# A change to a kernel

A Trainium2 kernel in raw Bass. Each change is traced through the code before it is run; then its result is given, and at the end why.

## The inputs

From the reference program:

~~~python
D_MODEL = 1024
BATCH = 1
SEQ = 256
DEPTH = 1
GRID_W = 64
CTX_LEN = 256
FNET_DIM = 512
FNET_GROUPS = 4
FNET_GROUP_DIM = FNET_DIM // FNET_GROUPS
HG_DIM = 512
HG_HEADS = 4
HG_HEAD_DIM = HG_DIM // HG_HEADS
HG_CHUNK = 16
D_FF = 2816
CONV_K = 3
N_MOD = 6
EPS = 1e-6
OFF_FNET = 0
OFF_Q = OFF_FNET + FNET_DIM
OFF_FF = OFF_Q + HG_DIM
OFF_FB = OFF_FF + HG_DIM
OFF_I = OFF_FB + HG_DIM
OFF_G = OFF_I + HG_DIM
OFF_GA = OFF_G + HG_DIM
OFF_GB = OFF_GA + D_MODEL
IN_DIM = OFF_GB + D_MODEL
CHUNK = 64
N_PREV_CHUNKS = 8
BAND = N_PREV_CHUNKS + 1
D_MIX = D_MODEL
HEAD_DIM = 64
ATTN_WIDTH = D_MIX // 2
N_ATTN_HEADS = ATTN_WIDTH // HEAD_DIM
CONV_WIDTH = D_MIX // 4
POOL_WIDTH = D_MIX - ATTN_WIDTH - CONV_WIDTH
POOL_WINDOWS = (2, 4, 8, 16)
N_POOL_GROUPS = len(POOL_WINDOWS)
POOL_GROUP = POOL_WIDTH // N_POOL_GROUPS
REL_CLIP = 128
D_IN = 3 * ATTN_WIDTH + 3 * CONV_WIDTH + POOL_WIDTH
D_FF_2 = 4 * D_MODEL
NEG_INF = -1e30
_drawn_inputs = setup_inputs
def setup_inputs(seed=0):
    out = dict(first_inputs(seed))
    for name, value in second_inputs(seed + 1).items():
        if name != "x":
            out[name + "_2"] = value
    return out
def setup_inputs(seed=0):
    import zlib
    import numpy as np
    out = dict(_drawn_inputs(seed))
    spreads = {}
    factors = {'ctx': 8.0,
     'c_ctx': 8.0,
     'hg_lb': 8.0,
     'hg_onorm_g': 4.155,
     'ffn_conv_b': 7.899,
     'q_norm_g_2': 8.0,
     'k_norm_g_2': 8.0,
     'rel_bias_2': 6.403}
    for name, (base, spread) in spreads.items():
        noise = np.random.default_rng([zlib.crc32(name.encode()), seed]).standard_normal(out[name].shape)
        drawn = base * np.exp(spread * noise) if base else spread * noise
        out[name] = jnp.asarray(drawn.astype(out[name].dtype))
    for name, factor in factors.items():
        out[name] = (out[name] * factor).astype(out[name].dtype)
    return out
~~~

## The kernel

This version passes the check below. Parts that the changes do not touch are left out, as marked.

~~~python
import numpy as np
import concourse.bass as bass
from concourse import mybir
F32 = mybir.dt.float32
F32R = mybir.dt.float32r
U8 = mybir.dt.uint8
ALU = mybir.AluOpType
ACT = mybir.ActivationFunctionType
AX = mybir.AxisListType
P = 128
T = 256
D = 1024
KT = D // P
# ... lines 14 to 35 left out
def chunk_plan():
# ... lines 37 to 46 left out
    for i in range(22):
        plan.append(("ffn_up", i, 2048))
# ... lines 49 to 58 left out
def weight_tables():
    plan = chunk_plan()
    place = {(name, i): n for n, (name, i, _) in enumerate(plan)}
    split = [(name, i) for name, i, _ in plan if name not in ("ada_p", "ada_hi")]
    turn = {key: q for q, key in enumerate(split)}
    by_pool, by_dve, both = [], [], []
# ... lines 65 to 71 left out
    lo_marks = [[(who, int(at[q])) for who, by, at in (("lo_pool", by_pool, pool_at), ("lo_dve", by_dve, dve_at))
                 if by[q]] for q in range(len(split))]
    return plan, place, split, turn, by_pool, by_dve, both, lo_marks
def product_tables(split):
    ends, groups, claimed, emptied = {}, 0, {}, []
    for name, i in split:
        n = {"w_a": 2, "w_b": 2}.get(name, 1)
        if name == "w_in" and 2 <= i < 8 or (name, i) in (("w_out", 3), ("w_out_2", 3)):
            n = 2
        if (name, i) in (("ffn_down", 10), ("w_mlp2", 15)):
            n = 4
        groups += n
        ends[name, i] = groups
        if name == "w_in":
            e = ([("q_done", i + 1)] if i < 2 else [("f_sig", 2 * i - 3), ("f_sig", 2 * i - 2)] if i < 6 else
                 [("v_done", 2 * i - 11), ("v_done", 2 * i - 10)] if i < 8 else [("fu_done", i - 7)] if i < 10 else
                 [("sg_done", i - 9)] if i < 12 else [("ga_done", i - 11)] if i < 16 else [("gb_done", i - 15)])
        elif name in ("w_a", "w_b"):
            e = [(f"gate_{name[2]}", 2 * i + 1), (f"gate_{name[2]}", 2 * i + 2)]
        elif name in ("w_out", "w_out_2"):
            x = "x1" if name == "w_out" else "x3"
            e = [(x, 2 * i + 2)] if i < 3 else [(x, 7), (x, 8)]
        elif name == "ffn_up":
            e = [("conv", 16 * i + 16)]
        elif name == "w_in_2":
            e = [("proj", i + 1)] if i < 4 else [("val_2", 2 * i - 6)] if i < 6 else [("proj", i - 1)]
        elif name == "w_mlp1":
            e = [("relu", i + 1)]
        else:
            e = []
        claimed[name, i] = len(emptied)
        emptied += e
    return ends, claimed, emptied
MISC = [(f"c{n}", "c_silu", n + 1) for n in range(4)]
MISC += [("ada0", "shift_row", 1), ("colx", "rms_in", 1), ("ada1", "shift_row", 2), ("mod0", "mod", 3),
         ("mod1", "mod", 6), ("ada2", "shift_row", 3), ("ada3", "shift_row", 4), ("mod2", "mod", 9),
         ("mod3", "mod", 12), ("colc", "rms_in", 2), ("rowc", "h1_mul", 16)]
MISC += [(f"ctx_t{n}", "ktt", n + 1) for n in range(4)] + [(f"diag{n}", "diag_out", n + 1) for n in range(2)]
MISC += [(f"lev{n}", "lev_out", n + 1) for n in range(4)] + [(f"state{n}", "st_done", n + 1) for n in range(2)]
MISC += [(f"lev{n}", "lev_out", n + 1) for n in (4, 5)] + [(f"dft1{n}", "t1_done", 2 * n + 2) for n in range(2)]
MISC += [(f"lev{n}", "lev_out", n + 1) for n in range(6, 14)]
MISC += [(f"dft2{n}", "yf_fold", 2 * n + 2) for n in range(2)] + [(f"wide{n}", "wide_out", n + 1) for n in range(2)]
MISC += [(f"out{n}", "on_done", n + 1) for n in range(2)] + [("rdo_col", "rdo_rms", 1)]
MISC += [(f"rdo_row{n}", "rdo_gain", 2 * n + 2) for n in range(2)] + [("col1", "rms_x", 1)]
MISC2 = [("rows2", "rr_done", 2), ("qkc0", "qk_rms", 1), ("qkc1", "qk_rms", 2), ("qkc2", "qk_rms", 3),
         ("kn0", "k_norm", 1), ("qkc3", "qk_rms", 4), ("kn1", "k_norm", 2)]
MISC2 += [(f"sc{n}", "score", (4, 6, 8, 12, 14, 16)[n]) for n in range(6)]
MISC2 += [(f"pt{n}", "pt_done", n + 1) for n in range(6)] + [("pool", "pool_out", 2)]
MISC2 += [(f"av{n}", "mix_lo", n + 3) for n in range(2)] + [("col3", "rms_x", 2), ("rows3", "rr_done", 3)]
def misc_tables():
    where, before = {}, {}
    last = {}
    for n, (name, sem, value) in enumerate(MISC, 1):
        b = 3 + n % 5
        where[name], before[name] = b, last.get(b)
# ... lines 127 to 133 stand in the diff
        where[name], before[name] = b, last[b]
        last[b] = (sem, value)
    return where, before, acc1, [last[b] for b in (4, 5, 6, 7)]
SEMS = """vec_in c_in cctx_in ident_in x_in ctx_in raw0 raw1 raw2 raw3 ada_s0 ada_s1 ada_s2 ada_s3 ada_p0 ada_p1 ada_p2 stores
ones_set c2_silu lb_step lb_exp c_spread c_silu ada_dot ada_col shift_row shift_t mod sq_in sum_x sum_c col_in
rms_in rstd_in row_in h1_mul h1_hi h1_lo w_hi lo_pool lo_dve gemm q_done masks_set f_sig f_gate v_done xs_edge
one_minus scan k_ctx qf ks ctx_t ktt diag diag_out k_merged lev lev_out kf bp state_mm st_done dft1 t1_done
t1_mirror dft2 yf_even yf_fold yf_hi yf_lo wide wide_out o_mm on_done on_sq rdo_col rdo_rms rdo_rstd rdo_row
rdo_gain rdo_norm yh_hi yh_lo fu_done sg_done ga_done gb_done gate_a gate_b merged mg_hi mg_lo side mods x1 sq1
sq1_sum h2_mul h2_hi h2_lo mid conv silu gate a_hi a_lo x2 h3_hi sq2 h3_lo col2 rstd2 rms2 rr_done proj qk_sq qk_col
qk_rms qk_rstd k_row k_norm val_2 score_mm score row_max exp exp_rstd prob pt_mm pt_done x_norm pool_step pool_mm
pool_out conv_2 mix_hi mix_lo av x3 sq3 h4_hi h4_lo sq3_sum relu square f_hi f_lo tables_in late_in col_x rms_x
rstd_x row_x""".split()
def build(nc, io):
    s = {n: nc.alloc_semaphore(n) for n in SEMS}
    plan, place, split, turn, by_pool, by_dve, both, lo_marks = weight_tables()
    ends, claimed, emptied = product_tables(split)
    misc_bank, misc_free, acc1_free, acc2_free = misc_tables()
    starts = {split[q]: (ends[split[q - 1]] if q else 0) for q in range(len(split))}
    start = 16512
    cursor = [start]
    def put(name, shape, dt, offset):
        return nc.alloc_sbuf_tensor_at(name, shape, dt, offset=offset)
    def keep(name, shape, dt=F32):
        size = int(np.prod(shape[1:])) * (1 if dt == U8 else 4)
        t = put(name, shape, dt, cursor[0])
        cursor[0] += (size + 31) // 32 * 32
        return t
    raw = [keep(f"raw{i}", [P, CH]) for i in range(NRAW)]
    whi = [keep(f"whi{i}", [P, CH], F32R) for i in range(NHI)]
    wlo = [keep(f"wlo{i}", [P, CH], F32R) for i in range(NHI)]
    XR = keep("XR", [P, KT, T])
    con = keep("con", [P, NC])
    masks = keep("masks", [P, len(LEVELS), P], U8)
    vec = keep("vec", [P, NV])
    CB = keep("CB", [P, D])
    RC = keep("RC", [P, 64])
    ones = keep("ones", [P, T])
    eps = keep("eps", [P, 1])
    C2 = keep("C2", [P, KT, 2])
    MOD = keep("MOD", [P, 16, 2])
    warmed = keep("warmed", [P, 1])
    A1 = keep("A1", [P, KT, 2])
    MODX = keep("MODX", [P, 32])
    A2 = keep("A2", [P, KT])
    LBE = keep("LBE", [P, 8])
    LBM = keep("LBM", [P, 4])
    LB = keep("LB", [P, 4])
    LB1 = keep("LB1", [P, 4])
    MX = keep("MX", [P, 16])
    SM = keep("SM", [P, 16])
    RR = keep("RR", [P, T])
    RR1 = keep("RR1", [P, T])
    GG = keep("GG", [P, KT])
    G2 = keep("G2", [P, KT, 2])
    base = cursor[0]
    def area(name, shape, kb, dt=F32):
        return put(name, shape, dt, base + int(kb * 1024))
# ... lines 192 to 198 left out
    bank = [nc.alloc_psum_tensor(f"bank{i}", [P, 512], F32) for i in range(8)]
    def product(name, i, j=0):
        return bank[(claimed[name, i] + j + 1) % 3]
# ... lines 202 to 204 left out
        return RC[:, i:i + 1].to_broadcast([P, P])
    def two(ap):
        return ap.rearrange("p (a t) -> p a t", a=2)
    CX = area("CX", [P, KT, T], 32)
    MASKF = area("MASKF", [P, len(LEVELS), P], 40)
    CBX = area("CBX", [P, D], 44)
    def at(t):
        return (start + [*raw, *whi, *wlo].index(t) * CH * 4 - base) / 1024
    ada_buf = {}
    for name, i, kb in (("ada_s", 0, at(whi[1])), ("ada_p", 0, at(wlo[1])), ("ada_s", 1, 64), ("ada_p", 1, 88),
                        ("ada_s", 2, 56), ("ada_p", 2, at(whi[2])), ("ada_s", 3, at(wlo[2]))):
        ada_buf[name, i] = area(f"{name}{i}", [P, CH], kb)
    ada_buf["ada_p", 3] = raw[0]
    CROW = area("CROW", [1, 2 * D], at(wlo[0]))
    MR = area("MR", [2, 4, 2 * P], 96)
    HN = area("HN", [P, 2, KT, T], 72)
    H1h = area("H1h", [P, 2, KT, T], 0, F32R)
    H1l = area("H1l", [P, 2, KT, T], 16, F32R)
    SPARE = [area(f"SPARE{i}", [P, D], 48 + 4 * i) for i in range(2)]
    F = area("F", [P, 2, 2, NH, T], 32)
    K = area("K", [P, 2, 2, NH, T], 48)
    Q = area("Q", [P, NH, T], 96)
    XS = area("XS", [P, 2, NH, T], 72)
    FU = area("FU", [P, NH, T], 76)
    SG = area("SG", [P, NH, T], 88)
    GA = area("GA", [P, 2 * NH, T], 8)
    GB = area("GB", [P, 2 * NH, T], 24)
    QFP = area("QF", [P, 2 * (NH * T + LEVELS[-1])], 40)
    QF = QFP[:, 0:2 * NH * T].rearrange("p (d a t) -> p d a t", d=2, a=NH)
    QB = {h: QFP[:, 0:2 * (NH * T + h)].rearrange("p (two x) -> p two x", two=2) for h in LEVELS}
    KM = area("KM", [P, NH, T], 96)
    A = area("A", [P, 2, NH, T], 56)
    VX = area("VX", [P, 2, NH, P], 68)
    KS = area("KS", [P, NH, T], 72)
    KTT = area("KTT", [P, 2, 2, NH, P], 80)
    VC = area("VC", [P, 2, NH, P], 88)
    ST = area("ST", [P, 2, NH, P], 92)
    T1 = area("T1", [P, 2, NH, T], 80)
    YFh = area("YFh", [P, NH, T], 72, F32R)
    YFl = area("YFl", [P, NH, T], 76, F32R)
    YF = area("YF", [P, NH, T], 64)
    SQo = area("SQo", [P, NH, T], 80)
    RSo = area("RSo", [P, NH, T], 84)
    ON = area("ON", [P, NH, T], 64)
    YHh = area("YHh", [P, NH, T], 48, F32R)
    YHl = area("YHl", [P, NH, T], 52, F32R)
    MGh = area("MGh", [P, KT, T], 0, F32R)
    MGl = area("MGl", [P, KT, T], 16, F32R)
    SQ1 = area("SQ1", [P, KT, T], 48)
    TMP1 = area("TMP1", [P, KT, T], 40)
    H2h = area("H2h", [P, KT, T], 24, F32R)
    H2l = area("H2l", [P, KT, T], 32, F32R)
    BI = area("BI", [P, 8, 384], 72)
    PW = area("PW", [P, 2, P], 96)
    NA = 8
# ... lines 260 to 267 stand in the diff
    PP = area("PP", [P, 20, T], 0)
    SQq = [area(f"SQq{i}", [P, 2, T], 20 + 2 * i) for i in range(2)]
    PT = area("PT", [P, 3, 8, P], 56)
    VV = area("VV", [P, 2, NH, P], 68)
    SCR = area("SCR", [P, 8 * 384], 84)
    SX = [SCR[:, 0:8 * P].rearrange("p (h s) -> p h s", h=8), SCR[:, 8 * P:8 * 384].rearrange("p (h s) -> p h s", h=8)]
    MXh = area("MXh", [P, KT, T], 40, F32R)
    MXl = area("MXl", [P, KT, T], 48, F32R)
    Z = area("Z", [P, 2, T], 72)
    YC = area("YC", [P, 2, T], 74)
    M2 = area("M2", [P, 2, T], 76)
    M4 = area("M4", [P, 2, T], 78)
    M8 = area("M8", [P, T], 80)
    M16 = area("M16", [P, T], 81)
    PM = area("PM", [P, 2, T], 82)
    UP = area("UP", [P, 2, T], 97)
    SQ3 = area("SQ3", [P, KT, T], 72)
    H4h = area("H4h", [P, KT, T], 8, F32R)
    H4l = area("H4l", [P, KT, T], 16, F32R)
    NF = 8
    FH = area("FH", [P, NF, T], 24, F32R)
    FL = area("FL", [P, NF, T], 32, F32R)
    FR = [area(f"FR{i}", [P, 2, T], 88 + 2 * i) for i in range(2)]
    FQ = [area(f"FQ{i}", [P, 2, T], 92 + 2 * i) for i in range(2)]
    dft_l = c("dft_l").rearrange("p (t s n) -> p t s n", t=2, s=2)
    cw = v("conv_w").rearrange("p (f w) -> p f w", w=9)
    cw2 = v("conv_w_2").rearrange("p (f w) -> p f w", w=3)
    lbr = v("hg_lb").rearrange("p (r h) -> p r h", r=2)
    LBE2 = LBE[:, :].rearrange("p (r h) -> p r h", r=2)
    taps = [(dr, dc) for dr in (0, -1, 1) for dc in (0, -1, 1) if (dr, dc) != (0, 0)]
    H = P // 2
    def halves(ap, h):
        return ap.rearrange("p (b two h) -> p b two h", two=2, h=h)
    def weight_free(e, q):
        if q == 0:
            e.wait_ge(s["c_spread"], 4)
        elif q == 1:
            e.wait_ge(s["ada_dot"], 4)
            e.wait_ge(s["ada_col"], 1)
        elif q == 2:
            e.wait_ge(s["ada_col"], 3)
        else:
            e.wait_ge(s["gemm"], ends[split[q - NHI]])
    def low_part(e, q, sem, cols):
        if q == 2:
            e.wait_ge(s["ada_dot"], 16)
        e.wait_ge(s["w_hi"], q + 1)
        step = PIECE if sem == "lo_pool" else cols.stop - cols.start
        for a in range(cols.start, cols.stop, step):
            part = slice(a, a + step)
            m = e.tensor_tensor(wlo[q % NHI][:, part], raw[place[split[q]] % NRAW][:, part],
                                whi[q % NHI][:, part].bitcast(F32), ALU.subtract)
        m.then_inc(s[sem], 1)
    def sync(e):
        def load(n):
            name, i, _ = plan[n]
            if n >= NRAW:
# ... lines 325 to 329 left out
                else:
                    for who, value in lo_marks[turn[gone]]:
# ... lines 332 to 352 left out
        for n in range(8, len(plan)):
            if n == place["ffn_up", 2] + 5:
# ... lines 355 to 362 left out
    def gpsimd(e):
# ... lines 364 to 370 left out
        for m, n in enumerate((4, 2, 1)):
# ... lines 372 to 384 left out
    def scalar(e):
        done = [0]
        def high(upto):
            while done[0] <= min(upto, len(split) - 1):
                q = done[0]
                done[0] += 1
                n = place[split[q]]
                weight_free(e, q)
                e.wait_ge(s[f"raw{n % NRAW}"], 16 * (n // NRAW + 1))
                e.activation(whi[q % NHI][:, :], raw[n % NRAW][:, :], ACT.Copy).then_inc(s["w_hi"], 1)
        def warm(func):
            e.activation(warmed[:, 0:1], eps[:, 0:1], func)
        def root(b, n, width, where, sem):
            e.activation(RC[:, where:where + n], bank[b][:, 0:n], ACT.Sqrt, bias=eps[:, 0:1],
# ... lines 399 to 403 left out
        e.activation(C2[:, :, :], v("c2").rearrange("p (k j) -> p k j", j=2), ACT.Silu).then_inc(s["c2_silu"], 1)
        e.wait_ge(s["lb_step"], 2)
        e.activation(LBE[:, :], LBE[:, :], ACT.Exp).then_inc(s["lb_exp"], 1)
        for n in range(4):
            row = CBX if n // 2 else CB
            e.wait_ge(s["c_spread"], n + 1)
            e.activation(row[:, n % 2 * 512:n % 2 * 512 + 512], bank[misc_bank[f"c{n}"]][:, :],
                         ACT.Silu).then_inc(s["c_silu"], 1)
# ... lines 412 to 415 left out
        def shift_copy(i):
            e.wait_ge(s["ada_col"], i + 1)
            e.activation(MR[:, i, :], bank[misc_bank[f"ada{i}"]][0:2, 0:2 * P], ACT.Copy).then_inc(s["shift_row"], 1)
# ... lines 419 to 428 left out
        high(0)
# ... lines 430 to 432 left out
        high(1)
# ... lines 434 to 436 left out
        high(2)
# ... lines 438 to 442 left out
        def merge_keys(li):
# ... lines 444 to 450 left out
            for d in range(2):
                e.activation(halves(flat(KM[:, :, :]), h)[:, :, d, :], halves(flat(K[:, 0, d, :, :]), h)[:, :, d, :],
                             ACT.Copy).then_inc(s["k_merged"], 1)
        project_evict("w_in", 0, flat(Q[:, 0:2, :]), ACT.Silu, "q_done")
        input_high(1, range(0, 4))
        project_evict("w_in", 1, flat(Q[:, 2:4, :]), ACT.Silu, "q_done")
        input_high(1, range(4, 8))
        high(3)
        for i in range(2, 20):
            high(i + 2)
# ... lines 461 to 470 left out
            elif i < 8:
                two_ = slice(2 * (i - 6), 2 * (i - 6) + 2)
                for j, dst in enumerate((VC, VX)):
                    e.wait_ge(s["gemm"], starts["w_in", i] + j + 1)
                    e.activation(dst[:, :, two_, :],
                                 product("w_in", i, j)[:, :].rearrange("p (t f c) -> p t f c", t=2, f=2),
                                 ACT.Copy).then_inc(s["v_done"], 1)
            elif i < 10:
                e.wait_ge(s["k_ctx"], 2)
                project_evict("w_in", i, flat(FU[:, 2 * (i - 8):2 * (i - 8) + 2, :]), ACT.Copy, "fu_done")
            elif i < 12:
                e.wait_ge(s["state_mm"], 2)
                project_evict("w_in", i, flat(SG[:, 2 * (i - 10):2 * (i - 10) + 2, :]), ACT.Silu, "sg_done")
# ... lines 484 to 487 left out
            if i == 6:
                for n in range(4):
                    e.wait_ge(s["ctx_t"], n + 1)
                    e.activation(flat(KTT[:, n // 2, n % 2, :, :]), bank[misc_bank[f"ctx_t{n}"]][:, :],
                                 ACT.Copy).then_inc(s["ktt"], 1)
                for t in range(2):
                    e.wait_ge(s["diag"], t + 1)
                    e.activation(A[:, t, :, t * P:(t + 1) * P],
                                 bank[misc_bank[f"diag{t}"]][:, :].rearrange("p (h t) -> p h t", h=NH),
                                 ACT.Copy).then_inc(s["diag_out"], 1)
                merge_keys(0)
            if i == 9:
                for d in range(2):
                    e.wait_ge(s["state_mm"], d + 1)
                    e.activation(flat(ST[:, d, :, :]), bank[misc_bank[f"state{d}"]][:, :],
                                 ACT.Copy).then_inc(s["st_done"], 1)
            if i == 10:
                for t in range(2):
                    src = bank[misc_bank[f"dft1{t}"]][:, :].rearrange("p (g n) -> p g n", g=NH)
                    e.wait_ge(s["dft1"], t + 1)
                    e.activation(T1[:, t, :, 0:H + 1], src[:, :, 0:H + 1], ACT.Copy).then_inc(s["t1_done"], 1)
                    e.activation(T1[:, t, :, P + 1:P + H], src[:, :, H + 1:P], ACT.Copy).then_inc(s["t1_done"], 1)
            if 7 <= i < 13:
                merge_keys(i - 6)
            if i == 14:
                for gp in range(2):
                    y = YF[:, 2 * gp:2 * gp + 2, :]
                    e.wait_ge(s["dft2"], gp + 1)
                    e.activation(y[:, :, 0:P + 1], two(bank[misc_bank[f"dft2{gp}"]][:, :])[:, :, 0:P + 1],
                                 ACT.Copy).then_inc(s["yf_even"], 1)
                    e.wait_ge(s["yf_fold"], 2 * gp + 2)
                    e.activation(YFh[:, 2 * gp:2 * gp + 2, :], y, ACT.Copy).then_inc(s["yf_hi"], 1)
                for d in range(2):
                    ts = slice(P, T) if d == 0 else slice(0, P)
                    e.wait_ge(s["wide"], d + 1)
                    e.activation(A[:, d, :, ts], bank[misc_bank[f"wide{d}"]][:, :].rearrange("p (h t) -> p h t", h=NH),
                                 ACT.Copy).then_inc(s["wide_out"], 1)
            if i == 15:
                e.wait_ge(s["yf_lo"], 2)
                for hp in range(2):
                    e.wait_ge(s["o_mm"], hp + 1)
                    e.activation(flat(ON[:, 2 * hp:2 * hp + 2, :]), bank[misc_bank[f"out{hp}"]][:, :],
                                 ACT.Copy).then_inc(s["on_done"], 1)
                    e.wait_ge(s["on_done"], hp + 1)
                    e.activation(SQo[:, 2 * hp:2 * hp + 2, :], ON[:, 2 * hp:2 * hp + 2, :],
                                 ACT.Square).then_inc(s["on_sq"], 1)
            if i == 16:
                e.wait_ge(s["rdo_col"], 1)
                root(misc_bank["rdo_col"], 8, P, 8, "rdo_rms")
            if i == 17:
                for hp in range(2):
                    e.wait_ge(s["rdo_norm"], hp + 1)
                    e.activation(YHh[:, 2 * hp:2 * hp + 2, :], ON[:, 2 * hp:2 * hp + 2, :],
                                 ACT.Copy).then_inc(s["yh_hi"], 1)
        high(turn["w_b", 1])
        for i in range(2):
            high(turn["w_b", i] + 2)
            for n in (2 * i, 2 * i + 1):
                e.wait_ge(s["merged"], n + 1)
                e.activation(MGh[:, 2 * n:2 * n + 2, :], GA[:, 2 * n:2 * n + 2, :], ACT.Copy).then_inc(s["mg_hi"], 1)
        warm(ACT.Sqrt)
        for i in range(4):
            high(turn["w_out", i] + 2)
            for f, n in ([(2 * i, 2)] if i < 3 else [(6, 1), (7, 1)]):
                e.wait_ge(s["x1"], f + n)
                e.activation(SQ1[:, f:f + n, :], XR[:, f:f + n, :], ACT.Square).then_inc(s["sq1"], 1)
        e.wait_ge(s["col_x"], 1)
        root(misc_bank["col1"], 2, D, 0, "rms_x")
        warm(ACT.Silu)
        for k in range(KT):
            e.wait_ge(s["h2_mul"], k + 1)
            e.activation(H2h[:, k, :], TMP1[:, k, :], ACT.Identity, bias=MODX[:, 8 + k:9 + k]).then_inc(s["h2_hi"], 1)
        def gated_high(i):
# ... lines 561 to 567 stand in the diff
                b = product("ffn_up", i)
                e.wait_ge(s["gemm"], ends["ffn_up", i])
                if i >= 4:
                    e.wait_ge(s["gate"], i - 3)
                for j in range(2):
# ... lines 573 to 584 stand in the diff
                high(turn["ffn_down", (i - 5) // 2] + 2)
        high(turn["ffn_down", 10] + 2)
        e.wait_ge(s["mods"], 4)
        for i in range(4):
            e.wait_ge(s["x2"], 2 * i + 2)
            for k in (2 * i, 2 * i + 1):
                e.activation(H3h[:, k, :], XR[:, k, :], ACT.Identity, scale=GG[:, k:k + 1]).then_inc(s["h3_hi"], 1)
            e.activation(SQ2[:, 2 * i:2 * i + 2, :], XR[:, 2 * i:2 * i + 2, :], ACT.Square).then_inc(s["sq2"], 1)
        def qk_squares(i):
            e.wait_ge(s["proj"], i + 1)
            if i >= 2:
                e.wait_ge(s["qk_col"], i - 1)
            e.activation(SQq[i % 2][:, :, :], PP[:, 2 * i:2 * i + 2, :], ACT.Square).then_inc(s["qk_sq"], 1)
        def qk_root(i):
            e.wait_ge(s["qk_col"], i + 1)
            root(misc_bank[f"qkc{i}"], 8, 64, 16 + 8 * i, "qk_rms")
        high(turn["w_in_2", 0] + 2)
        e.wait_ge(s["rstd2"], 3)
        e.activation(RC[:, 0:4], RC[:, 0:4], ACT.Sqrt).then_inc(s["rms2"], 1)
        high(turn["w_in_2", 1] + 2)
        e.wait_ge(s["row_x"], 2)
        b = bank[misc_bank["rows2"]]
        e.activation(RR1[:, :], b[:, T:2 * T], ACT.Copy).then_inc(s["rr_done"], 1)
        e.activation(RR[:, :], b[:, 0:T], ACT.Copy).then_inc(s["rr_done"], 1)
        qk_squares(0)
        qk_squares(1)
        qk_root(0)
        high(turn["w_in_2", 2] + 2)
        qk_squares(2)
        qk_root(1)
        high(turn["w_in_2", 3] + 2)
        qk_squares(3)
        qk_root(2)
        high(turn["w_in_2", 4] + 2)
        qk_root(3)
        high(turn["w_in_2", 6] + 2)
        def exponents(g):
            for t in range(2):
                e.wait_ge(s["row_max"], 2 * g + 2)
                for n in range(4 * g, 4 * g + 4):
                    at_ = 8 * g + 4 * t + n % 4
                    e.activation(SX[t][:, n, :], SX[t][:, n, :], ACT.Exp, bias=MX[:, 8 * t + n:8 * t + n + 1],
                                 accum_out=SM[:, at_:at_ + 1]).then_inc(s["exp"], 1)
        def turn_probabilities(g):
            for n in range(3):
                e.wait_ge(s["pt_mm"], 3 * g + n + 1)
                e.activation(PT[:, n, 4 * g:4 * g + 4, :].rearrange("p a b -> p (a b)"),
                             bank[misc_bank[f"pt{3 * g + n}"]][:, :], ACT.Copy).then_inc(s["pt_done"], 1)
        exponents(0)
        high(turn["w_in_2", 7] + 2)
        exponents(1)
        high(turn["w_in_2", 8] + 2)
        turn_probabilities(0)
        high(turn["w_in_2", 9] + 2)
        turn_probabilities(1)
        e.wait_ge(s["pool_out"], 2)
        e.activation(MXh[:, 6:8, :], UP[:, :, :], ACT.Copy).then_inc(s["mix_hi"], 1)
        e.wait_ge(s["conv_2"], 8)
        e.activation(MXh[:, 4:6, :], YC[:, :, :], ACT.Copy).then_inc(s["mix_hi"], 1)
        for tp in range(2):
            e.wait_ge(s["av"], tp + 1)
            e.activation(MXh[:, 2 * tp:2 * tp + 2, :], two(bank[misc_bank[f"av{tp}"]][:, :]),
                         ACT.Copy).then_inc(s["mix_hi"], 1)
        warm(ACT.Sqrt)
        for i in range(4):
            high(turn["w_out_2", i] + 2)
# ... lines 651 to 656 left out
        high(turn["w_mlp1", 0] + 2)
# ... lines 658 to 660 left out
        e.activation(RR[:, :], bank[misc_bank["rows3"]][:, 0:T], ACT.Copy).then_inc(s["rr_done"], 1)
        for i in range(18):
            if i < 16:
                high(turn["w_mlp1", i] + 2)
# ... lines 665 to 670 left out
                e.activation(FH[:, at_:at_ + 2, :], FQ[i % 2][:, :, :], ACT.Copy).then_inc(s["f_hi"], 1)
            if i >= 2:
                high(turn["w_mlp2", i - 2] + 2)
    def vector(e):
# ... lines 675 to 681 left out
        def reciprocal(n, where, wait, sem):
            e.wait_ge(s[wait[0]], wait[1])
            e.reciprocal(RC[:, where:where + n], RC[:, where:where + n]).then_inc(s[sem], 1)
# ... lines 685 to 711 left out
        def scales(t, j):
            n = t.stop - t.start
            where = slice(8 + t.start, 8 + t.stop)
            e.tensor_tensor(MOD[:, where, j], MOD[:, where, j], v("ada_b", where.start, n).unsqueeze(2),
# ... lines 716 to 718 left out
            e.scalar_tensor_tensor(A1[:, t, j], MOD[:, where, j], 1.0, v("norm1_g", t.start, n).unsqueeze(2),
# ... lines 720 to 722 left out
        def modulation(i):
# ... lines 724 to 726 left out
            e.tensor_tensor(MOD[:, 2 * i:2 * i + 2, :],
                            bank[misc_bank[f"mod{i}"]][:, 0:4].rearrange("p (f j) -> p f j", j=2),
# ... lines 729 to 759 left out
        for m, n in enumerate((4, 2, 1)):
# ... lines 761 to 769 left out
        input_tiles(0, XR, bank[0], [0, 1])
        modulation(1)
        input_tiles(0, XR, bank[0], [2, 3])
# ... lines 773 to 776 left out
        input_tiles(0, XR, bank[0], [4, 5])
# ... lines 778 to 780 left out
        input_tiles(0, XR, bank[0], [6, 7])
# ... lines 782 to 786 left out
        input_tiles(1, CX, bank[misc_bank["rowc"]], range(0, 4))
        input_tiles(1, CX, bank[misc_bank["rowc"]], range(4, 8))
# ... lines 789 to 791 left out
        def decay():
            for n, (x, d) in enumerate(((1, 0), (1, 1), (0, 0), (0, 1))):
# ... lines 794 to 835 left out
        def level(li):
            for t in range(2):
# ... lines 838 to 842 left out
                e.copy_predicated(A[:, t, :, t * P:(t + 1) * P], masks[:, li, :].unsqueeze(1).to_broadcast([P, NH, P]),
                                  bank[misc_bank[f"lev{2 * li + t}"]][:, :].rearrange("p (h t) -> p h t", h=NH)
# ... lines 845 to 847 left out
        for i in range(2, 20):
# ... lines 849 to 873 left out
            if i == 14:
                for gp in range(2):
                    y = YF[:, 2 * gp:2 * gp + 2, :]
                    sin = two(bank[misc_bank[f"dft2{gp}"]][:, :])[:, :, P + 1:T]
# ... lines 878 to 887 left out
            if i == 17:
                e.wait_ge(s["sg_done"], 2)
                e.wait_ge(s["on_sq"], 2)
                for hp in range(2):
                    e.wait_ge(s["rdo_row"], hp + 1)
                    for j in range(2):
                        h = 2 * hp + j
                        e.scalar_tensor_tensor(RSo[:, h, :], bank[misc_bank[f"rdo_row{hp}"]][:, j * T:(j + 1) * T],
# ... lines 896 to 902 left out
                                    YHh[:, 2 * hp:2 * hp + 2, :].bitcast(F32), ALU.subtract).then_inc(s["yh_lo"], 1)
        e.wait_ge(s["ga_done"], 4)
        for n in range(4):
            e.wait_ge(s["gemm"], starts["w_a", 0] + n + 1)
            e.tensor_tensor(flat(GA[:, 2 * n:2 * n + 2, :]), product("w_a", n // 2, n % 2)[:, :], flat(GA[:, 2 * n:2 * n + 2, :]),
                            ALU.mult).then_inc(s["gate_a"], 1)
        e.wait_ge(s["gb_done"], 4)
        for n in range(4):
            f = slice(2 * n, 2 * n + 2)
            e.wait_ge(s["gemm"], starts["w_b", 0] + n + 1)
            e.tensor_tensor(flat(GB[:, f, :]), product("w_b", n // 2, n % 2)[:, :], flat(GB[:, f, :]), ALU.mult).then_inc(s["gate_b"], 1)
            e.wait_ge(s["gate_b"], n + 1)
            e.wait_ge(s["gate_a"], n + 1)
            e.tensor_tensor(GA[:, f, :], GA[:, f, :], GB[:, f, :], ALU.add).then_inc(s["merged"], 1)
            e.wait_ge(s["mg_hi"], n + 1)
            e.tensor_tensor(MGl[:, f, :], GA[:, f, :], MGh[:, f, :].bitcast(F32), ALU.subtract).then_inc(s["mg_lo"], 1)
        e.wait_ge(s["side"], 32)
        e.tensor_tensor(MODX[:, :], MODX[:, :], v("ada_b", 16, 32), ALU.add).then_inc(s["mods"], 1)
        e.wait_ge(s["mods"], 1)
        e.tensor_copy(G2[:, :, 0], ones[:, 0:KT]).then_inc(s["mods"], 1)
        e.tensor_tensor(G2[:, :, 1], v("final_g"), v("final_g"), ALU.mult).then_inc(s["mods"], 1)
        e.tensor_tensor(GG[:, :], v("final_g"), v("norm1_g_2"), ALU.mult).then_inc(s["mods"], 1)
        e.scalar_tensor_tensor(A2[:, :], MODX[:, 16:24], 1.0, v("norm2_g"), ALU.add, ALU.mult).then_inc(s["mods"], 1)
        def add_to_x(src, f, gate, sem):
            for k in f:
                e.scalar_tensor_tensor(XR[:, k, :], src[:, k % 2 * T:k % 2 * T + T],
                                       1.0 if gate is None else MODX[:, gate + k:gate + k + 1], XR[:, k, :],
                                       ALU.mult, ALU.add).then_inc(s[sem], 1)
        def project(name, gate, x, sq, sq_sem, sum_sem, lower):
            for i in range(3):
                e.wait_ge(s["gemm"], starts[name, i] + 1)
                add_to_x(product(name, i), (2 * i, 2 * i + 1), gate, x)
                lower((2 * i, 2 * i + 1))
                if i:
                    e.wait_ge(s[sq_sem], i + 1)
                    if i == 2:
                        e.wait_ge(s[sum_sem], 1)
                    e.tensor_tensor(sq[:, 0:2, :], sq[:, 0:2, :], sq[:, 2 * i:2 * i + 2, :],
                                    ALU.add).then_inc(s[sum_sem], 1)
            for j in range(2):
                e.wait_ge(s["gemm"], starts[name, 3] + j + 1)
                add_to_x(product(name, 3, j), (6 + j,), gate, x)
                lower((6 + j,))
        project("w_out", 0, "x1", SQ1, "sq1", "sq1_sum", lambda ks: None)
        reciprocal(2, 0, ("rms_x", 1), "rstd_x")
        e.wait_ge(s["row_x"], 1)
        e.wait_ge(s["mods"], 5)
        e.wait_ge(s["x1"], 8)
        def h2_low(k):
            e.wait_ge(s["h2_hi"], k + 1)
            e.scalar_tensor_tensor(H2l[:, k, :], TMP1[:, k, :], MODX[:, 8 + k:9 + k], H2h[:, k, :].bitcast(F32),
                                   ALU.add, ALU.subtract).then_inc(s["h2_lo"], 1)
        for k in range(KT):
            e.scalar_tensor_tensor(TMP1[:, k, :], XR[:, k, :], A2[:, k:k + 1], bank[misc_bank["row1"]][:, 0:T],
                                   ALU.mult, ALU.mult).then_inc(s["h2_mul"], 1)
# ... lines 958 to 969 stand in the diff
                    o = y[:, j, :].rearrange("p (r c) -> p r c", c=64)
                    r0, r1, c0, c1 = max(0, -dr), min(4, 4 - dr), max(0, -dc), min(64, 64 - dc)
                    tap = 3 * (dr + 1) + dc + 1
                    if m:
                        e.wait_ge(s["conv"], n + 2 * m - 1 + j)
                    e.scalar_tensor_tensor(o[:, r0:r1, c0:c1], z[:, r0 + dr:r1 + dr, c0 + dc:c1 + dc],
                                           cw[:, f, tap:tap + 1], o[:, r0:r1, c0:c1], ALU.mult,
                                           ALU.add).then_inc(s["conv"], 1)
# ... lines 978 to 997 stand in the diff
                e.scalar_tensor_tensor(H3l[:, k, :], XR[:, k, :], GG[:, k:k + 1], H3h[:, k, :].bitcast(F32),
                                       ALU.mult, ALU.subtract).then_inc(s["h3_lo"], 1)
        low(turn["w_in_2", 0])
        for i in range(4):
            e.wait_ge(s["gemm"], starts["ffn_down", 10] + i + 1)
            add_to_x(bank[4 + i], (2 * i, 2 * i + 1), 24, "x2")
            if i:
                h3_low(i - 1)
        h3_low(3)
        b = bank[misc_bank["col2"]]
        e.wait_ge(s["col2"], 4)
        e.tensor_scalar(RC[:, 0:2], b[:, 0:4:2], 1.0 / D, EPS, ALU.mult, ALU.add).then_inc(s["rstd2"], 1)
        e.tensor_scalar(RC[:, 2:4], b[:, 1:4:2], 1.0 / D, None, ALU.mult).then_inc(s["rstd2"], 1)
        e.wait_ge(s["rstd2"], 2)
        e.scalar_tensor_tensor(RC[:, 2:4], RC[:, 0:2], EPS, RC[:, 2:4], ALU.mult, ALU.add).then_inc(s["rstd2"], 1)
        reciprocal(4, 0, ("rms2", 1), "rstd2")
        def project_in(i):
            e.wait_ge(s["gemm"], starts["w_in_2", i] + 1)
            if i == 0:
                e.wait_ge(s["rr_done"], 2)
            e.tensor_tensor(PP[:, 2 * i:2 * i + 2, :], two(product("w_in_2", i)[:, :]),
                            RR[:, :].unsqueeze(1).to_broadcast([P, 2, T]), ALU.mult).then_inc(s["proj"], 1)
        def values_2(i):
            two_ = slice(2 * (i - 4), 2 * (i - 4) + 2)
            e.wait_ge(s["gemm"], starts["w_in_2", i] + 1)
            for t in range(2):
                e.tensor_scalar(VV[:, t, two_, :],
                                product("w_in_2", i)[:, t * T:(t + 1) * T].rearrange("p (f c) -> p f c", f=2),
                                RC[:, 2 + t:3 + t], None, ALU.mult).then_inc(s["val_2"], 1)
        def qk_rstd(i):
            reciprocal(8, 16 + 8 * i, ("qk_rms", i + 1), "qk_rstd")
        def k_norm(i):
            x = flat(PP[:, 2 * i:2 * i + 2, :])
            e.wait_ge(s["k_row"], i - 1)
            e.wait_ge(s["qk_sq"], i + 1)
            e.scalar_tensor_tensor(x, x, v("k_g"), bank[misc_bank[f"kn{i - 2}"]][:, :], ALU.mult,
                                   ALU.mult).then_inc(s["k_norm"], 1)
        bi = BI[:, :, :].rearrange("p a b -> p (a b)")
        def scores(g):
            if g == 0:
                e.wait_ge(s["late_in"], 32)
            for m, (t, n0, per) in enumerate(((0, 4 * g, 4), (1, 4 * g, 2), (1, 4 * g + 2, 2))):
                ns = P * (t + 1)
                b = bank[misc_bank[f"sc{3 * g + m}"]]
                e.wait_ge(s["score_mm"], 3 * g + m + 1)
                for n in range(per):
                    h = HORDER[n0 + n]
                    col = 16 + 8 * (h // 4) + 2 * (2 * (h // 2 % 2) + t) + h % 2
                    off = 8 * P * t + (n0 + n) * ns
                    e.scalar_tensor_tensor(SX[t][:, n0 + n, :], b[:, n * ns:(n + 1) * ns], RC[:, col:col + 1],
                                           bi[:, off:off + ns], ALU.mult, ALU.add).then_inc(s["score"], 1)
            e.wait_ge(s["score"], 8 * g + 8)
            for t in range(2):
                e.tensor_reduce(MX[:, 8 * t + 4 * g:8 * t + 4 * g + 4], SX[t][:, 4 * g:4 * g + 4, :], AX.X, ALU.max,
                                negate=True).then_inc(s["row_max"], 1)
# ... lines 1053 to 1060 left out
        def pooling():
# ... lines 1062 to 1072 left out
            for n, (f, src, w) in enumerate(((0, M2[0:64, 0, :], 2), (0, M4[64:128, 0, :], 4), (1, M8[0:64, :], 8),
# ... lines 1074 to 1125 left out
        for f in range(2):
            e.tensor_scalar(UP[:, f, :], bank[misc_bank["pool"]][:, f * T:(f + 1) * T], v("pool_scale", f, 1), None,
# ... lines 1128 to 1133 left out
        for tp in range(2):
            mix_low(two(bank[misc_bank[f"av{tp}"]][:, :]), 2 * tp, 3 + tp)
# ... lines 1136 to 1143 left out
        for i in range(18):
            if i < 16:
                low(turn["w_mlp1", i] + 2)
# ... lines 1147 to 1163 left out
            if i >= 2:
                low(turn["w_mlp2", i - 2] + 2)
        for i in range(4):
            e.wait_ge(s["gemm"], starts["w_mlp2", 15] + i + 1)
            add_to_x(bank[4 + i], (2 * i, 2 * i + 1), None, "x3")
    def tensor(e):
        def weights(name, i):
            q = turn[name, i]
# ... lines 1172 to 1182 left out
        def misc(name):
            if misc_free[name]:
                e.wait_ge(s[misc_free[name][0]], misc_free[name][1])
            return bank[misc_bank[name]]
# ... lines 1187 to 1190 left out
        def rows(b, cols, sem):
            for i, col in enumerate(cols):
                m = e.matmul(b[:, i * P:(i + 1) * P], col, ident, start=True, stop=True)
            m.then_inc(s[sem], 1)
        def by_tokens(b, h, l, xh, xl, ready=None):
            part = lambda w, k: w[:, :].rearrange("p (f k c) -> p f k c", f=2, k=KT)[:, :, k, :]
            for k in range(KT):
                if ready is not None:
                    ready(k)
                for t in range(2):
                    out = b[:, t * T:(t + 1) * T].rearrange("p (f c) -> p f c", f=2)
                    th, tl = xh[:, k, t * P:(t + 1) * P], xl[:, k, t * P:(t + 1) * P]
                    for n, (x, w) in enumerate(((th, part(h, k)), (tl, part(h, k)), (th, part(l, k)))):
# ... lines 1204 to 1206 left out
        def transposes(name, sem, srcs):
            b = misc(name)
            for n, src in enumerate(srcs):
# ... lines 1210 to 1255 left out
        rows(bank[0], [wide(0), wide(1)], "row_in")
# ... lines 1257 to 1287 left out
        def pair(name, i, xh, xl, ks=range(KT), ready=None, apart=False, midway=None):
            h, l = weights(name, i)
            bs = [group(name, i), group(name, i, 1)] if apart else [group(name, i)] * 2
            todo = [(n, k, j) for j in range(2) for n, k in enumerate(ks)] if apart else [
                (n, k, j) for n, k in enumerate(ks) for j in range(2)]
# ... lines 1293 to 1302 left out
        for i in range(2, 20):
# ... lines 1304 to 1314 left out
            elif i < 8:
                h, l = weights("w_in", i)
                for j, x in enumerate((1, 0)):
# ... lines 1318 to 1448 left out
        def contract(name, j, xh, xl, slots, hi_sem, lo_sem, per, last):
# ... lines 1450 to 1454 left out
            for m_, (n, f) in enumerate(todo):
# ... lines 1456 to 1459 left out
                m = mm3(bank[4 + f // 2][:, f % 2 * T:(f % 2 + 1) * T], h, l, (n * KT + f) * P, xh[:, k % slots, :],
# ... lines 1461 to 1465 left out
        for i in range(24):
            if i < 22:
                pair("ffn_up", i, H2h, H2l, ready=h2_ready if i == 0 else None)
            if i >= 5 and i % 2:
                contract("ffn_down", (i - 5) // 2, AH, AL, NA, "a_hi", "a_lo", 1, 21)
        contract("ffn_down", 10, AH, AL, NA, "a_hi", "a_lo", 1, 21)
        def residual_columns(b, i):
# ... lines 1473 to 1477 left out
            m.then_inc(s["col2"], 1)
# ... lines 1479 to 1481 left out
        b2 = bank[misc_bank["col2"]]
        def midway_0():
            misc("col2")
# ... lines 1485 to 1508 left out
        def scores(g):
            for m_, (t, n0, per) in enumerate(((0, 4 * g, 4), (1, 4 * g, 2), (1, 4 * g + 2, 2))):
# ... lines 1511 to 1518 left out
        def turn_probabilities(g):
            for n, (t, c0) in enumerate(((0, 0), (1, 0), (1, P))):
# ... lines 1521 to 1622 left out
def constants():
# ... lines 1624 to 1634 left out
    both = np.stack([np.cos(ang) * s, -np.sin(ang) * s])
# ... lines 1636 to 1644 left out
    for n, h in enumerate(LEVELS):
        masks[:, n] = (i[:, None] // (2 * h) == i[None, :] // (2 * h)) & (i[:, None] // h != i[None, :] // h)
    return con, masks
def bias_rows(rel):
    t, s = np.arange(T)[:, None], np.arange(T)[None, :]
    full = rel[:, np.clip(t - s, -128, 128) + 128]
    full = np.where((s // 64 <= t // 64)[None], full, np.float32(-1e30)).astype(rel.dtype)
# ... lines 1652 to 1655 left out
def kernel(**inputs):
# ... lines 1657 to 1676 left out
    arrays = {
# ... lines 1678 to 1688 left out
        "ffn_up": tiles(g["ffn_up"][0], 2, [f for i in range(22) for f in (i, i + 22)]),
# ... lines 1690 to 1703 left out
~~~

## The check

Each version is built for the chip and then run in the instruction-level simulator with its race detector on. The run must end, and the outputs must be finite and agree with the reference within bounds. A version can fail by a data race, a semaphore race, a deadlock, NaN or inf, wrong values, a read of memory that it has not written, or a refusal by the build. The simulator fills memory that was never written with NaN and refuses most reads of bytes that still belong to an earlier tile. The race detector takes semaphore waits and drains, with what follows from them, as order. Queue order serves between TensorE's matmuls and transposes, except in the row-tile case below; on another engine it does not order a compute instruction's write after an earlier compute instruction's read, whatever the distance. It also counts as data races, when nothing orders them, two engines on one PSUM bank and 32-partition quadrant, reads included; two matmuls from different row tiles of one tiling mode into one bank and quadrant; and two Pool instructions in which different Q7 cores both read or both write the same 16 partitions, the cores being counted from each operand's start partition. A wait on an engine's compute instruction covers its earlier compute instructions. Most reads of SBUF or PSUM bytes last written under another tensor's name are refused, padding included.

## Change 1, to the kernel above

~~~diff
--- before.py
+++ after.py
@@ -127,7 +127,7 @@
         last[b] = (sem, value)
     where["row1"], before["row1"] = 3, last[3]
     acc1 = [last[b] for b in (4, 5, 6, 7)]
-    where["col2"], before["col2"] = 3, ("h2_mul", 8)
+    where["col2"], before["col2"] = 3, ("a_lo", 22)
     last = {3: ("rstd2", 2), **{4 + i: ("x2", 2 * i + 2) for i in range(4)}}
     for n, (name, sem, value) in enumerate(MISC2, 1):
         b = 3 + n % 5
@@ -260,8 +260,7 @@
     AH = area("AH", [P, NA, T], 0, F32R)
     AL = area("AL", [P, NA, T], 8, F32R)
     Y = [area(f"Y{i}", [P, 2, T], (56, 58, 64, 66)[i]) for i in range(4)]
-    SI = [area(f"SI{i}", [P, T], 60 + i) for i in range(2)]
-    AT = [area(f"AT{i}", [P, T], 62 + i) for i in range(2)]
+    SI, AT = bank[3][:, 0:T], bank[3][:, T:2 * T]
     SQ2 = area("SQ2", [P, KT, T], 48)
     H3h = area("H3h", [P, KT, T], 24, F32R)
     H3l = area("H3l", [P, KT, T], 32, F32R)
@@ -561,7 +560,7 @@
             e.wait_ge(s["gate"], i + 1)
             if i >= NA:
                 e.wait_ge(s["gemm"], ends["ffn_down", (i - NA) // 2])
-            e.activation(AH[:, i % NA, :], AT[i % 2][:, :], ACT.Copy).then_inc(s["a_hi"], 1)
+            e.activation(AH[:, i % NA, :], AT, ACT.Copy).then_inc(s["a_hi"], 1)
         for i in range(24):
             if i < 22:
                 high(turn["ffn_up", i] + 2)
@@ -573,12 +572,17 @@
                     f = i + 22 * j
                     e.activation(Y[i % 4][:, j, :], b[:, j * T:(j + 1) * T], ACT.Identity, bias=v("conv_b", f, 1),
                                  scale=cw[:, f, 4:5]).then_inc(s["mid"], 1)
-                high(turn["ffn_up", i] + 3)
-            if i >= 2:
-                gated_high(i - 2)
             if 1 <= i < 23:
                 e.wait_ge(s["conv"], 16 * (i - 1) + 15)
-                e.activation(SI[(i - 1) % 2][:, :], Y[(i - 1) % 4][:, 0, :], ACT.Silu).then_inc(s["silu"], 1)
+                if i == 1:
+                    e.wait_ge(s["h2_mul"], 8)
+                else:
+                    e.wait_ge(s["a_lo"], i - 1)
+                e.activation(SI, Y[(i - 1) % 4][:, 0, :], ACT.Silu).then_inc(s["silu"], 1)
+            if i < 22:
+                high(turn["ffn_up", i] + 3)
+            if 1 <= i < 23:
+                gated_high(i - 1)
             if i == 22:
                 warm(ACT.Sqrt)
             if i >= 5 and i % 2:
@@ -958,12 +962,13 @@
             if k:
                 h2_low(k - 1)
         h2_low(KT - 1)
-        def convolve(i):
+        def convolve(i, part):
             y = Y[i % 4]
             b = product("ffn_up", i)
             n = 16 * i
             e.wait_ge(s["mid"], 2 * i + 2)
-            for m, (dr, dc) in enumerate(taps):
+            for m in range(4 * part, 4 * part + 4):
+                dr, dc = taps[m]
                 for j in range(2):
                     f = i + 22 * j
                     z = b[:, j * T:(j + 1) * T].rearrange("p (r c) -> p r c", c=64)
@@ -978,20 +983,20 @@
         def gated(i):
             e.wait_ge(s["silu"], i + 1)
             e.wait_ge(s["conv"], 16 * i + 16)
-            if i >= 2:
-                e.wait_ge(s["a_lo"], i - 1)
-            e.tensor_tensor(AT[i % 2][:, :], SI[i % 2][:, :], Y[i % 4][:, 1, :], ALU.mult).then_inc(s["gate"], 1)
+            e.tensor_tensor(AT, SI, Y[i % 4][:, 1, :], ALU.mult).then_inc(s["gate"], 1)
         def gated_low(i):
             e.wait_ge(s["a_hi"], i + 1)
-            e.tensor_tensor(AL[:, i % NA, :], AT[i % 2][:, :], AH[:, i % NA, :].bitcast(F32),
+            e.tensor_tensor(AL[:, i % NA, :], AT, AH[:, i % NA, :].bitcast(F32),
                             ALU.subtract).then_inc(s["a_lo"], 1)
-        for i in range(24):
-            if i >= 2:
-                gated(i - 2)
+        for i in range(23):
             if i < 22:
-                convolve(i)
-            if i >= 2:
-                gated_low(i - 2)
+                convolve(i, 0)
+            if i:
+                gated(i - 1)
+            if i < 22:
+                convolve(i, 1)
+            if i:
+                gated_low(i - 1)
         def h3_low(i):
             for k in (2 * i, 2 * i + 1):
                 e.wait_ge(s["h3_hi"], k + 1)
~~~

### Trace

1. Hunks in order.
 a. `before["col2"]` becomes `("a_lo", 22)` in place of `("h2_mul", 8)`; bank 3.
 b. `SI` and `AT`, two SBUF tiles each at 60–63 KiB, become the halves `bank[3][:, 0:T]` and `bank[3][:, T:2 * T]`.
 c. `gated_high` reads the single `AT`.
 d. The ScalarE loop moves the Silu ahead of `high(... + 3)`, adds a wait on `h2_mul` 8 or `a_lo` i-1, and runs `gated_high(i - 1)` after it, in trip i.
 e. `convolve` takes a `part`: four taps, eight instructions.
 f. `gated` loses its `a_lo` wait; `gated` and `gated_low` use one `SI` and one `AT`.
 g. The VectorE loop has 23 trips: half a convolution, `gated(i-1)`, the other half, `gated_low(i-1)`.

2. Operand legality. `activation(SI, Y...)` writes fp32 to PSUM from SBUF. `tensor_tensor(AT, SI, Y[i % 4][:, 1, :])` has one PSUM input and one SBUF input. `gated_low` reads `AT` from PSUM and `AH` from SBUF. The convolution reads `z` from PSUM and `o` from SBUF. The Trainium skill's PSUM page limits a VectorE instruction to one PSUM tensor input and asks for 4-byte write dtypes; each of these keeps both rules. `bank` is [P, 512] fp32, so two halves of 256 columns fill 2 KiB exactly. `bank` is defined before `SI`. Legal.

3. Do other users share bank 3 during the feed-forward part? `product` takes `% 3`, so banks 0–2. `contract` uses `bank[4 + f // 2]`, banks 4–7. Bank 3 holds `row1` before and `col2` after. `row1` is read by the `TMP1` instructions, each of which increments `h2_mul`; the first Silu, in trip i=1, waits `h2_mul` 8. On the later side, `misc("col2")` waits `a_lo` 22, and `gated_low(21)` is the 22nd increment. TensorE is kept out in between, as far as the printed lines show; the body of `group` is left out.

4. Are ScalarE and VectorE ever in bank 3 together? The PSUM page calls any two engines on one bank and quadrant a collision, reads included, so each neighbouring pair needs an order. For column j (trip i=j+1):
 - Silu j: `wait_ge(s["a_lo"], i - 1)` is a_lo >= j, hence after `gated_low(j-1)`.
 - `gated(j)`: waits `silu` >= j+1.
 - `gated_high(j)`: waits `gate` >= j+1.
 - `gated_low(j)`: waits `a_hi` >= j+1.
 With j=0: h2_mul 8, silu 1, gate 1, a_hi 1, a_lo 1. With j=10: a_lo 10, silu 11, gate 11, a_hi 11, a_lo 11. With j=21: a_lo 21, silu 22, gate 22, a_hi 22, a_lo 22. The two engines alternate strictly.

5. The removed wait in `gated` was on `a_lo` i-1, guarding the double-buffered `AT`. With one `AT`, `gated(j)` overwrites what `gated_low(j-1)` read on the same VectorE queue and `gated_high(j-1)` read on ScalarE. Queue order does not cover the first of these. `gated(j)` waits `silu` j+1, and that Silu had waited `a_lo` j, which is the completion of `gated_low(j-1)`. That one had waited `a_hi` j. Both reads are ordered by transitivity.
 `gated_low(j)` reads `AT` written by VectorE itself: `a_hi` j+1 follows `gate` j+1. The Silu overwriting `SI` follows `gated(j-1)` through `a_lo` j as well.

6. The split convolution. Part 0 gives m=0..3 and part 1 gives m=4..7; there are eight taps, so none is lost. For i=0, part 0 raises `conv` to 8; m=4, j=0 waits n+7, which is reached, and j=1 waits n+8. For i=5, n=80: part 0 ends at 88, part 1 starts with a wait for 87 and ends at 96. `gated(i-1)` stands between the parts and waits 16(i-1)+16 = 16i, all of the previous trip's increments. The Silu waits 16(i-1)+15, the last j=0 tap; `gated` waits for the last j=1 tap. All increments come from VectorE in order, so no ambiguous increment arises.

7. Does the new order close a cycle? ScalarE trip i: mid(i), then conv 16i-1 and a_lo i-1, Silu(i-1), `high`, gate i, `gated_high(i-1)`. VectorE trip i: mid 2i+2, eight tap instructions, silu i, `gated(i-1)`, eight tap instructions, a_hi i, `gated_low(i-1)`.
 - i=0: ScalarE emits mid 1, 2 and goes on; VectorE runs all 16 tap instructions.
 - i=1: ScalarE emits mid 3, 4, finds conv 15 and h2_mul 8, writes `SI`, then waits gate 1. VectorE has mid 4, does part 0, finds silu 1, gives gate 1. ScalarE gives a_hi 1; VectorE finishes part 1 and gives a_lo 1.
 - i=10: mid(10) needs gate 7, already given; Silu(9) needs conv 159 and a_lo 9, both from VectorE trip 9, which needs a_hi 9 from ScalarE trip 9.
 - i=22: no mid; Silu(21) needs conv 351 and a_lo 21 from VectorE trip 21. VectorE trip 22 runs only `gated(21)` and `gated_low(21)`.
 Every need points back or to an earlier place in the same trip. All 22 columns are covered on both engines.

8. `high(turn["ffn_up", i] + 3)` now stands between Silu and `gated_high`. It may wait on `gemm`, raw loads and the weight buffers. NHI and the plan's interleaving are left out; with three buffers, which the indices `whi[2]`, `wlo[2]` suggest as a minimum, the newest dependency is the product `ffn_up` i, already awaited by mid(i). A larger NHI points further back.
 In TensorE's trip i, `contract` covers columns i-5 and i-4 and so needs a_lo i-3. ScalarE in trip i has already got a_lo i-1 before this `high`, so even a dependency through that contraction is satisfiable.

9. The slot reuse in `gated_high(i)` for i >= 8 waits `ends["ffn_down", (i - 8) // 2]`. `gated_high(8)` now runs in ScalarE trip 9 and needs contraction 0, run in TensorE trip 5 on columns 0 and 1. `gated_high(21)` in trip 22 needs contraction 6, from TensorE trip 17. Running one trip earlier leaves ample lag. `AL` is written after `a_hi`, hence after the same gemm.

10. Reuse of `Y[i % 4]`: mid(4) overwrites the tile of column 0 after `gate` 1. That gate follows silu 1, ScalarE's own read, and conv 16. Mid(21) waits gate 18, column 17's. This chain holds with the new loop. ScalarE reading product(i) and VectorE reading product(i-1) use consecutive `claimed` entries, so different banks.

11. The freed bytes at 60–63 KiB gain no new reader. `warm(ACT.Sqrt)` at i=22 still follows the last Silu. `col2` finds bank 3 with its written bits as `row1` left them, since engine writes do not change them; its matmul flags are left out, but only the data underneath changed.

12. Weighing. No fault was found in the printed lines. The riskiest new access is the Silu write into bank 3 beside VectorE's use of the same bank, and `e.wait_ge(s["a_lo"], i - 1)` closes it, with `("a_lo", 22)` closing the far end. The remaining doubt lies in left-out uses of bank 3 and in the weight plan. The forecast is that the version passes.

Verdict before the run: it passes the check (chance of passing: 90 in 100).

### Result

The version passed the check. It also gave the right result on a Trainium2 chip.

## Why change 1 passed

A near version failed with a data race:

~~~text
PsumBankConflict: PSUM bank conflict (core 0): DVE READ(bank3) and the earlier Activation WRITE(bank3) both use PSUM bank 3, partitions 0-31, and nothing orders them: the earlier instruction is Activation instruction #162 and engine DVE is only synchronized with Activation instructions through #161.
Prior Instruction I-801 : ACT Activation wait:S[conv]>=31 out=[dt.float32@bank3_set:[[512, 128], [1, 256]]] in=[dt.float32@Y1_136_set:[[512, 128], [1, 256]], 0, 1, 0] func=ActivationFunctionType.Silu  update:S[silu]++1
[cut]
~~~

From that version to this one:

~~~diff
--- before.py
+++ after.py
@@ -573,12 +573,15 @@
                     e.activation(Y[i % 4][:, j, :], b[:, j * T:(j + 1) * T], ACT.Identity, bias=v("conv_b", f, 1),
                                  scale=cw[:, f, 4:5]).then_inc(s["mid"], 1)
-                high(turn["ffn_up", i] + 3)
-            if i >= 2:
-                gated_high(i - 2)
             if 1 <= i < 23:
                 e.wait_ge(s["conv"], 16 * (i - 1) + 15)
                 if i == 1:
                     e.wait_ge(s["h2_mul"], 8)
+                else:
+                    e.wait_ge(s["a_lo"], i - 1)
                 e.activation(SI, Y[(i - 1) % 4][:, 0, :], ACT.Silu).then_inc(s["silu"], 1)
+            if i < 22:
+                high(turn["ffn_up", i] + 3)
+            if 1 <= i < 23:
+                gated_high(i - 1)
             if i == 22:
                 warm(ACT.Sqrt)
@@ -960,10 +963,11 @@
                 h2_low(k - 1)
         h2_low(KT - 1)
-        def convolve(i):
+        def convolve(i, part):
             y = Y[i % 4]
             b = product("ffn_up", i)
             n = 16 * i
             e.wait_ge(s["mid"], 2 * i + 2)
-            for m, (dr, dc) in enumerate(taps):
+            for m in range(4 * part, 4 * part + 4):
+                dr, dc = taps[m]
                 for j in range(2):
                     f = i + 22 * j
@@ -980,6 +984,4 @@
             e.wait_ge(s["silu"], i + 1)
             e.wait_ge(s["conv"], 16 * i + 16)
-            if i:
-                e.wait_ge(s["a_lo"], i)
             e.tensor_tensor(AT, SI, Y[i % 4][:, 1, :], ALU.mult).then_inc(s["gate"], 1)
         def gated_low(i):
@@ -987,11 +989,13 @@
             e.tensor_tensor(AL[:, i % NA, :], AT, AH[:, i % NA, :].bitcast(F32),
                             ALU.subtract).then_inc(s["a_lo"], 1)
-        for i in range(24):
-            if i >= 2:
-                gated(i - 2)
+        for i in range(23):
             if i < 22:
-                convolve(i)
-            if i >= 2:
-                gated_low(i - 2)
+                convolve(i, 0)
+            if i:
+                gated(i - 1)
+            if i < 22:
+                convolve(i, 1)
+            if i:
+                gated_low(i - 1)
         def h3_low(i):
             for k in (2 * i, 2 * i + 1):
~~~

The rule comes from the check's list and from the Trainium skill's PSUM page: two engines in one bank and 32-partition quadrant must be ordered, even at different columns. `SI` and `AT` are halves of `bank[3]`, so ScalarE's Silu and VectorE's `gated_low` collide although they touch different columns.

The easiest break is Silu j against `gated_low(j-1)`. Now `e.wait_ge(s["a_lo"], i - 1)` holds the Silu until `gated_low(j-1)` has completed. `silu`, `gate`, `a_hi` and `a_lo` then pass the bank back and forth strictly. `h2_mul` 8 guards the near end and `("a_lo", 22)` the far end.

The near version lacked that wait. Its trip 2 ran `gated_high(0)`, then a Silu with only `conv` 31, which is 16·1+15, so column 1. The message names that Silu's write as ACT #162 and shows VectorE synchronized only through #161, likely `gated_high(0)`. The VectorE read is not named; it is likely `gated_low(0)`, which waits `a_hi` 1 and nothing of the Silu. In the kernel before the change, `SI` and `AT` were separate SBUF tiles, so no bank was shared.

The chip run agreed for this version; the near version on a chip is not run.

The trace in hindsight. The forecast was right. Step 4 decided it: it ordered Silu j after `gated_low(j-1)` by `a_lo` j and followed the chain to a_lo 22. Step 5 found the same wait replacing the one removed from `gated`. Steps 3, 8 and 11 leaned on left-out lines: the body of `group`, NHI and the weight plan, and the matmul flags of `col2`. The pass settles for this run that no deadlock or bank conflict hides there, though not which lines ensure it.

To carry over. When SBUF scratch shared by two engines moves into one PSUM bank, check every pair of accesses by the two engines to that bank for a semaphore order, different columns and reads included, and not just the pairs that share data.
